# A change to a kernel

A Trainium2 kernel in Tile. Each change is traced through the code before it is run; then its result is given, and at the end why.

## The inputs

From the reference program:

~~~python
D_MODEL = 2048
BATCH = 1
SEQ = 256
DEPTH = 1
MEM_LEN = 256
HEAD_DIM = 128
GLA_HEADS = 4
GLA_DK = 64
GLA_DV = 128
GLA_LOWRANK = 16
GLA_TAU = 16.0
GLA_CHUNK = 64
NSA_HEADS = 8
NSA_KV_HEADS = 2
NSA_DK = HEAD_DIM
CMP_LEN = 32
CMP_STRIDE = 16
CMP_HIDDEN = 256
SEL_LEN = 64
SEL_TOPK = 16
WINDOW = 512
MEM_HEADS = 4
MEM_DK = HEAD_DIM
D_MIX = GLA_HEADS * GLA_DV + NSA_HEADS * NSA_DK + MEM_HEADS * MEM_DK
D_FF = 5632
MACARON_W = 0.5
QBLK = 128
ROPE_THETA = 10000.0
EPS = 1e-6
NEG_INF = -1e30
TINY = 1e-30
FORCE_SCORE = 1e4
IN_SIZES = (GLA_HEADS * GLA_DK, GLA_HEADS * GLA_DK, GLA_HEADS * GLA_DV, GLA_HEADS * GLA_DV, GLA_LOWRANK,
            NSA_HEADS * NSA_DK) + (NSA_KV_HEADS * NSA_DK,) * 6 + (NSA_HEADS * 3, MEM_HEADS * MEM_DK)
D_IN = sum(IN_SIZES)
kernel_name = 'hybrid_gla_nsa_memx_macaron'
~~~

The reference program's inputs, by name, type and shape:

~~~text
x: float32 [1, 256, 2048]
mem: float32 [1, 256, 2048]
positions: int32 [1, 256]
ffn1_norm: float32 [1, 2048]
ffn1_w_gate: float32 [1, 2048, 5632]
ffn1_w_up: float32 [1, 2048, 5632]
ffn1_w_down: float32 [1, 5632, 2048]
mix_norm: float32 [1, 2048]
w_in: float32 [1, 2048, 4648]
gla_w_a: float32 [1, 16, 256]
gla_b_a: float32 [1, 256]
gla_o_norm: float32 [1, 128]
nsa_q_norm: float32 [1, 128]
nsa_k_norm: float32 [1, 3, 128]
nsa_cmp_pos_k: float32 [1, 32, 128]
nsa_cmp_w1_k: float32 [1, 4096, 256]
nsa_cmp_w2_k: float32 [1, 256, 128]
nsa_cmp_pos_v: float32 [1, 32, 128]
nsa_cmp_w1_v: float32 [1, 4096, 256]
nsa_cmp_w2_v: float32 [1, 256, 128]
mem_in_norm: float32 [1, 2048]
w_mem_kv: float32 [1, 2048, 1024]
mem_q_norm: float32 [1, 128]
mem_k_norm: float32 [1, 128]
w_out: float32 [1, 2048, 2048]
ffn2_norm: float32 [1, 2048]
ffn2_w_gate: float32 [1, 2048, 5632]
ffn2_w_up: float32 [1, 2048, 5632]
ffn2_w_down: float32 [1, 5632, 2048]
final_norm: float32 [1, 2048]
~~~

## The kernel

This version passes the check below. Parts that the changes do not touch are left out, as marked.

~~~python
import math
from contextlib import ExitStack
import numpy as np
import concourse.bass as bass
import concourse.bacc as _bacc
import concourse.tile as tile
from concourse import mybir
from concourse.bass_utils import run_bass_kernel_spmd
F32 = mybir.dt.float32
F32R = mybir.dt.float32r
BF16 = mybir.dt.bfloat16
I32 = mybir.dt.int32
# ... lines 13 to 17 left out
D = 2048
# ... lines 19 to 38 left out
def _inv2pi_pieces():
# ... lines 40 to 44 left out
    for i in range(5):
# ... lines 46 to 48 left out
        out.append(float(top) * 2.0 ** (shift - 100))
    return out
PIECES = _inv2pi_pieces()
WIN = {
    "agq": [(1536, 1552), (4112, 4136), (0, 256)],
    "gkks": [(256, 512), (3088, 3344)],
    "gv": [(512, 1024)],
    "gr": [(1024, 1536)],
    "kcvc": [(2576, 3088)],
    "kwvs": [(3600, 3856), (3344, 3600)],
# ... lines 59 to 70 left out
KEPT, N_KEPT = _places(("sel", 32), ("mqn", 128), ("mkn", 128), ("gon", 128),
                       ("cmask", 32), ("wab", 256), ("posk", 32), ("posv", 32), ("w2k", 256), ("w2v", 256))
# ... lines 73 to 77 left out
def _gla_levels():
# ... lines 79 to 82 left out
    for o, s in enumerate((64, 32, 16, 8, 4, 2, 1)):
        blk = tok // s
        start = blk * s
        odd = blk % 2 == 1
        t9[o] = np.where(odd, (src >= start) & (src <= tok), (src > tok) & (src < start + s))
# ... lines 88 to 92 left out
def _layout(a):
# ... lines 94 to 109 left out
    def put(name, v):
        dst, (off, n) = next((arr, where[name]) for arr, where in ((gains, GAINS), (kept, KEPT), (early, EARLY))
                             if name in where)
        dst[:v.shape[0], off:off + n] = v
# ... lines 114 to 120 left out
    put("mqn", bc(a["mem_q_norm"][0]))
    put("mkn", bc(a["mem_k_norm"][0]))
# ... lines 123 to 128 left out
    put("wab", np.concatenate([a["gla_w_a"][0], a["gla_b_a"][0][None]], 0))
# ... lines 130 to 137 left out
    o["ident"] = np.eye(128, dtype=np.float32)
    t9, mk = _gla_levels()
    o["lev"] = np.ascontiguousarray(t9.transpose(1, 0, 2)).reshape(128, 9 * 128)
    o["lmask"] = np.ascontiguousarray(mk.transpose(1, 0, 2)).reshape(128, 8 * 128)
# ... lines 142 to 150 left out
    o["wout"] = _chunks(a["w_out"][0], 512)
# ... lines 152 to 156 left out
def _body(tc, A):
# ... lines 158 to 162 left out
    p_t16 = mk("t16", 4)
    P, sizes = {}, {}
    stages = ExitStack()
    def stage(name, sb, ps):
# ... lines 167 to 169 left out
        for n, b in ps.items():
            P[n] = stages.enter_context(tc.tile_pool(name=name + n, bufs=b, space=PSUM, reuse_waits="tile"))
        for n, kind in sb.items():
# ... lines 173 to 178 left out
    def mbank():
        return psum("px", "px")
    def tbank():
        return psum("pt" if "pt" in P else "px", "pt")
    def obank():
        return psum("po" if "po" in P else "px", "po")
    def sbuf(pool, name, dt, n=None):
# ... lines 186 to 193 left out
    def t512(name="t"):
        return sbuf("wk", name, F32)
# ... lines 196 to 201 left out
    def f(ap):
        return ap.bitcast(F32)
    ident = const.tile([128, 128], F32, name="ident")
    kept = const.tile([128, N_KEPT], F32, name="kept")
    gains = const.tile([128, N_GAINS], F32, name="gains")
    nc.sync.dma_start(gains, A["gains"])
    C = {n: kept[:, o:o + w] for n, (o, w) in KEPT.items()}
    C.update({n: gains[:, o:o + w] for n, (o, w) in GAINS.items()})
    identb = const.tile([128, 128], BF16, name="identb")
    maskb = const.tile([128, 2, 128], BF16, name="maskb")
    lmask = const.tile([128, 8, 128], U8, name="lmask")
    neghalf = const.tile([128, 1], F32, name="neghalf")
    pool.memset(neghalf, -0.5)
    levb = const.tile([128, 128], F32R, name="levb")
    cosg = {n: const.tile([128, 2, 128], F32, name="c" + n) for n in ("qn", "kn1", "kn2")}
    sing = {n: const.tile([128, 2, 128], F32, name="s" + n) for n in ("qn", "kn1", "kn2")}
    cosg["kn0"] = const.tile([128, 1, 128], F32, name="ckn0")
    sing["kn0"] = const.tile([128, 1, 128], F32, name="skn0")
    acc = keep.tile([128, 2, D], F32, name="acc")
    stage("f1", FFN_SB, FFN_PS)
    warm = t512("warm").bitcast(BF16)[:, :512]
    dve.memset(warm, 0.0)
    act.activation(small(1, "first"), neghalf, AF.Identity)
    pw = obank()
    for i in range(WARM):
        pe.matmul(pw, warm[:, :128], warm, start=i == 0, stop=i == WARM - 1)
    done = {}
    def split(r, parts=1):
        n = r.shape[1]
        h, l = hi(n), lo(n)
        for i in range(parts):
            sl = slice(i * n // parts, (i + 1) * n // parts)
# ... lines 234 to 242 stand in the diff
        n = src.shape[1]
        r = raw(n)
        for i in range(parts):
            sl = slice(i * n // parts, (i + 1) * n // parts)
            nc.sync.dma_start(r[:, sl], src[:, sl])
        h, l = split(r, parts)
        return h.rearrange("p (k n) -> p k n", k=2), l.rearrange("p (k n) -> p k n", k=2)
    def mm3(out, ah, al, wh, wl, first, last):
        pe.matmul(out, ah, wh, start=first, stop=False)
        pe.matmul(out, ah, wl, start=False, stop=False)
        return pe.matmul(out, al, wh, start=False, stop=last)
    def mmchunk(banks, ah, al, k0, w, first, last):
        h, l = w
        n = h.shape[2]
        for kk, t in ((0, 0), (1, 0), (0, 1), (1, 1)) if first else ((0, 0), (0, 1), (1, 0), (1, 1)):
            sl = slice(t * 128, t * 128 + 128)
            done["pe"] = mm3(banks[t][:, :n], ah[:, k0 + kk, sl], al[:, k0 + kk, sl], h[:, kk], l[:, kk],
                             first and kk == 0, last and kk == 1)
    def product(banks, ah, al, src, before=None, parts=1):
        for c in range(8):
            if before:
                before(c)
            mmchunk(banks, ah, al, 2 * c, chunk(src[c], parts if c == 0 else 1), c == 0, c == 7)
    def t16(name, dt=F32R):
        return p_t16.tile([128, 16, 256], dt, name=name, tag="t16")
    def rstd(ss, inv_n, n, np_=128):
        y = small(n, "y")[:np_]
        pool.tensor_scalar(y, ss, inv_n, EPS, op0=ALU.mult, op1=ALU.add)
        pool.tensor_tensor(y, y, neghalf[:np_].to_broadcast([np_, n]), op=ALU.pow)
        return y
    def scaled_split(dh, dl, src, g):
        act.activation(dh, src, AF.Identity, scale=g)
        dve.scalar_tensor_tensor(dl, src, g, f(dh), op0=ALU.mult, op1=ALU.subtract)
    def transposed(j, g, th, tl, ks=range(4)):
        for k in ks:
            if k % 2 == 0:
                pt = (tbank() if "pt" in P else bank()).rearrange("p (k t) -> p k t", k=2)
            b = 4 * j + k
            for t in range(2):
                pe.transpose(pt[:, k % 2, t * 128:t * 128 + 128], acc[:, t, b * 128:b * 128 + 128], ident)
            scaled_split(th[:, b], tl[:, b], pt[:, k % 2], g[:, b:b + 1])
    def square_acc(ss, j):
        for t in range(2):
            junk = t512("sq")
# ... lines 287 to 291 left out
    def combine(th, tl):
        sh, sl = t16("sh"), t16("sl")
        x = {}
        def whole(n, k0, t0):
            x[n] = raw().rearrange("p (k t) -> p k t", k=8)
            q = (slice(None), slice(k0, k0 + 8), slice(t0, t0 + 128))
            dve.tensor_add(x[n], f(th[q]), f(tl[q]))
        def put(i, n, op, a, b):
# ... lines 300 to 303 left out
            act.activation(h, x[n], AF.Copy)
# ... lines 305 to 310 left out
        return (sh, sl), lambda *at: steps.get(at, lambda: None)()
    def ffn(name, th, tl, r, after, before=lambda i: None, by_rows=None, plain=()):
        wg, wu, wd = A[name + "g"], A[name + "u"], A[name + "d"]
        rr = lambda t: r[:, t:t + 1]
        def hidden(g, gh, gl, t):
            pt = tbank().rearrange("p (k t) -> p k t", k=4)
            for k in range(4):
                pe.transpose(pt[:, k], g[:, k * 128:k * 128 + 128], ident)
            sl = slice(t * 128, t * 128 + 128)
            act.activation(gh[:, :, sl], pt, AF.Copy)
            dve.tensor_sub(gl[:, :, sl], pt, f(gh[:, :, sl]))
        def hidden_tiles(last=False):
            if last:
                x = t16("gl").rearrange("p (a k) t -> p a k t", a=4)
# ... lines 325 to 327 left out
        def add(j, t, pd):
            a = acc[:, t, j * 512:j * 512 + 512]
            dve.scalar_tensor_tensor(a, pd, 0.5, a, op0=ALU.mult, op1=ALU.add)
        def first_slab():
            pg, pu = [bank(), bank()], [bank(), bank()]
            s4, made = combine(th, tl)
            def in_gate(c):
                before(c)
                made("gate", c)
            def in_up(c):
                made("up", c)
                before(("up", c))
                if c == 7:
                    for t in range(2):
                        st = t512("sil")
                        act.activation(st, pg[t], AF.Silu, scale=rr(t))
                        sil.append(st)
            sil, gs = [], []
            product(pg, th, tl, wg[0], in_gate, 2)
            product(pu, th, tl, wu[0], in_up)
            for t in range(2):
                g = t512("g")
                dve.scalar_tensor_tensor(g, pu[t], rr(t), sil[t], op0=ALU.mult, op1=ALU.mult)
                gs.append(g)
            return s4, gs
        def down_fill(s, g2, j):
            cs = []
            def fill(t, pd=None):
                if not cs:
                    cs.extend(chunk(wd[j, 2 * s + i]) for i in range(2))
                pd = pd or mbank()
                sl = slice(t * 128, t * 128 + 128)
                for i, (h, l) in enumerate(cs):
                    for kk in range(2):
                        b = 2 * i + kk
                        mm3(pd, g2[0][:, b, sl], g2[1][:, b, sl], h[:, kk], l[:, kk], b == 0, b == 3)
                add(j, t, pd)
            return [lambda pd=None: fill(0, pd), lambda pd=None: fill(1, pd)]
        def slab(s, s4, work, sevens):
            sh, sl = (v.rearrange("p (q a) (b t) -> p q (a b) t", q=4, b=2) for v in s4)
            tok = slice(0, 128), slice(128, 256)
            A_ = lambda half, t: lambda b: (th[:, b + 8 * half, tok[t]], tl[:, b + 8 * half, tok[t]])
# ... lines 370 to 372 left out
            def times(n, left, u, w, first, last):
                if first and n not in banks:
                    banks[n] = mbank() if n == "x22" and sevens else bank()
# ... lines 376 to 378 left out
            def behind():
                for w in work.pop(steps[0], ()):
                    w()
                before((s, steps[0]))
# ... lines 383 to 385 left out
            def quarter(u):
                b12, b11, b21, b22 = (raw() for _ in range(4))
# ... lines 388 to 407 left out
            if sevens:
                p1, u2, d12, d22 = (t512("c") for _ in range(4))
                act.activation(p1, banks["p1"], AF.Copy)
# ... lines 411 to 414 left out
            for u in range(sevens, 4):
                b11, b12, b21, b22 = quarter(u)
                for half, g, v in ((0, b11, b12), (1, b21, b22)):
                    last = u == 3 and half == 1
                    for x, top, bottom in ((g, "p2", "p4"), (v, "q3", "x22")):
                        w = halves(x)
                        times(top, A_(half, 0), u, w, u == half == 0, last)
                        times(bottom, A_(half, 1), u, w,
                              half == 0 and u == (sevens if bottom == "x22" else 0), last)
                        behind()
            if not sevens:
                gs = []
                for t, (g, v) in enumerate((("p2", "q3"), ("p4", "x22"))):
                    y, z = t512("c"), t512("c")
                    act.activation(y, banks[g], AF.Silu, scale=rr(t))
                    dve.scalar_tensor_tensor(z, banks[v], rr(t), y, op0=ALU.mult, op1=ALU.mult)
                    gs.append(z)
# ... lines 432 to 435 left out
            dve.scalar_tensor_tensor(d12, d12, rr(0), p1, op0=ALU.mult, op1=ALU.mult)
# ... lines 437 to 439 left out
            dve.scalar_tensor_tensor(d22, d22, rr(1), u2, op0=ALU.mult, op1=ALU.mult)
            return [d12, d22]
        s4, gs = first_slab()
        for s in range(1, SLABS):
# ... lines 444 to 446 left out
            work = {at: [lambda t=t, gs=gs, g2=g2: hidden(gs[t], *g2, t)] for t, at in enumerate(turns)}
            n = len(fills) - (LATE if s == SLABS - 1 else 0)
            for at, w in zip(places, fills[:n]):
                work.setdefault(at, []).append(w)
# ... lines 451 to 453 left out
        for i, w in enumerate(fills[n:]):
# ... lines 455 to 457 left out
        for j in range(4):
            pd = [bank(), bank()]
            if by_rows and j == 3:
                cs = [chunk(wd[j, 2 * s + i]) for i in range(2)]
                for t in range(2):
                    sl = slice(t * 128, t * 128 + 128)
                    for i, (h, l) in enumerate(cs):
                        for kk in range(2):
                            b = 2 * i + kk
                            mm3(pd[t], g2[0][:, b, sl], g2[1][:, b, sl], h[:, kk], l[:, kk], b == 0, b == 3)
                    add(j, t, pd[t])
                    by_rows(t)
                continue
            for i in range(2):
                mmchunk(pd, *g2, 2 * i, chunk(wd[j, 2 * s + i]), i == 0, i == 1)
            for t in range(2):
                add(j, t, pd[t])
            after(j)
    hh, hl = t16("hh"), t16("hl")
    r1 = keep.tile([128, 2], F32, name="r1")
    ssx = keep.tile([128, 2, 4], F32, name="ssx")
    def load_x(c):
        r = t512("xT").rearrange("p (k t) -> p k t", k=2)
        nc.sync.dma_start(r, A["xT"][c])
        for k in range(2):
            b = 2 * c + k
            scaled_split(hh[:, b], hl[:, b], r[:, k], C["g1"][:, b:b + 1])
    def load_acc(j):
        sl = slice(j * 512, j * 512 + 512)
        nc.sync.dma_start(acc[:, :, sl], A["x"][:, :, sl])
    def constants():
        nc.sync.dma_start(kept, A["kept"])
        dve.tensor_copy(identb, ident)
        r = raw(1024)
        nc.sync.dma_start(r, A["lmask"])
        dve.tensor_copy(lmask.rearrange("p l t -> p (l t)"), r)
    def rotary():
        early = b4("early")[:, :N_EARLY]
        nc.sync.dma_start(early, A["early"])
        C.update({n: early[:, o:o + w] for n, (o, w) in EARLY.items()})
        posi = sbuf("ev", "posi", I32, 3)
        nc.sync.dma_start(posi, A["pos"])
        posf = small(3, "posf")
        yield
        dve.tensor_copy(posf, posi)
        for i in range(2):
            dve.tensor_copy(maskb[:, i], C["tri"])
        rots = b4("rot"), b4("rot")
# ... lines 506 to 508 left out
        dve.tensor_tensor(ang, C["inv"].unsqueeze(1).to_broadcast([128, 3, 64]),
                          posf.unsqueeze(2).to_broadcast([128, 3, 64]), op=ALU.mult)
# ... lines 511 to 513 left out
        yield
        def frac(dst, src):
            dve.tensor_scalar_add(q2, src, MAGIC)
            dve.tensor_scalar_add(q2, q2, -MAGIC)
            dve.tensor_sub(dst, src, q2)
        for part, n in ((f(ah), 5), (al, 4)):
            for i in range(n):
                dve.tensor_scalar_mul(q1, part, PIECES[i])
                frac(q1, q1)
                dve.tensor_add(tot, tot, q1)
                yield
# ... lines 525 to 527 left out
        yield
        act.activation(sn, tot, AF.Sin, scale=6.283185)
        act.activation(cs, q1, AF.Sin, scale=6.283185)
        for n in cosg:
            t0, nt = (2, 1) if n == "kn0" else (0, 2)
            for half in range(2):
                sl = slice(64 * half, 64 * half + 64)
                g = C[n][:, sl].unsqueeze(1).to_broadcast([128, nt, 64])
                dve.tensor_tensor(cosg[n][:, :, sl], cs[:, t0:t0 + nt], g, op=ALU.mult)
                dve.tensor_tensor(sing[n][:, :, sl], sn[:, t0:t0 + nt], g, op=ALU.mult)
            dve.tensor_scalar_mul(sing[n][:, :, 64:], sing[n][:, :, 64:], -1.0)
            yield
    def norm_mem():
        for t in range(2):
            for i in range(2):
                r = raw()
                nc.sync.dma_start(r, A["mem"][:, t, i * 1024:i * 1024 + 1024])
# ... lines 545 to 549 left out
    def norm_and_turn1(j):
        square_acc(ss1, j)
        transposed(j, C["mixg"], st1["h"], st1["l"])
    def after1(j):
        if j == 0:
            st1["h"], st1["l"] = t16("xh"), t16("xl")
        if j < 3:
            norm_and_turn1(j)
    def before1(at):
        if at in range(8):
            load_x(at)
        elif at[0] == "up":
            c = at[1]
            if c == 0:
                nc.sync.dma_start(ident, A["ident"])
# ... lines 565 to 570 left out
        elif at == (2, 10):
            constants()
        elif at == (3, 10):
# ... lines 574 to 576 left out
    r2, rm, r2q, r2n = (keep.tile([128, 2], F32, name=n) for n in ("r2", "rm", "r2q", "r2n"))
    def turn_last(c, ss, g, th, tl):
        if c in (1, 2):
            with behind_products():
                transposed(3, g, th, tl, range(2 * c - 2, 2 * c))
        if c == 4:
            with behind_products():
                square_acc(ss, 3)
    last_sums = []
    def last_of_ffn1(c):
        turn_last(c, ss1, C["mixg"], xh, xl)
        if c == 5:
            with behind_products():
                last_sums.extend((finish_ss(ss1), finish_ss(ssm)))
        if c == 7:
            with behind_products():
                dve.tensor_copy(r2, last_sums[0])
                dve.tensor_copy(rm, last_sums[1])
                dve.tensor_scalar_mul(r2q, r2, 0.125)
                dve.tensor_scalar_mul(r2n, r2, -1.0)
    def proj(name, before=None):
# ... lines 598 to 603 stand in the diff
    own = P["own"]
    sa, sb = (t16(n, F32).rearrange("p k t -> p (k t)") for n in ("sa", "sb"))
    part = lambda x, i, n: x[:, i * 512:i * 512 + n]
    lev = b4("lev", F32R).rearrange("p (l t) -> p l t", l=8)
    lab = b4("la", F32R)
    rot = rotary()
    def first_of_mix(c):
        last_of_ffn1(c)
        next(rot, None)
        if c == 5:
            load_levels()
    def load_levels():
        for dst, sl in ((lev.rearrange("p l t -> p (l t)"), slice(0, 1024)), (levb, slice(1024, 1152))):
            r = raw(sl.stop - sl.start)
            nc.sync.dma_start(r, A["lev"][:, sl])
            act.activation(dst, r, AF.Copy)
    b = proj("agq", first_of_mix)
    ga = own.tile([128, 2, 17], F32, name="ga")
    dve.memset(ga, 1.0)
    gates = own.tile([128, 56], F32, name="gates")[:, :48].rearrange("p (t n) -> p t n", t=2)
    gqk = [part(sa, t, 512) for t in range(2)]
    for t in range(2):
        s = r2[:, t:t + 1]
        scaled(ga[:, t, :16], b[t][:, :16], s)
        act.activation(gates[:, t], b[t][:, 16:40], AF.Exp, scale=r2n[:, t:t + 1])
        scaled(gqk[t][:, :256], b[t][:, 40:296], r2q[:, t:t + 1])
# ... lines 630 to 655 stand in the diff
    for t in range(2):
        s = r2[:, t:t + 1]
        scaled(gqk[t][:, 256:], b[t][:, :256], s)
        ks[t] = ev("ks", 256)
        scaled(ks[t], b[t][:, 256:], s)
    def headnorm(v, nh, np_=128):
        sq, ss = t512("sqh")[:np_, :nh * 128], small(nh, "ssh")[:np_]
        dve.tensor_mul(sq, v, v)
        dve.tensor_reduce(ss, sq.rearrange("p (h d) -> p h d", h=nh), op=ALU.add, axis=AX.X)
        return rstd(ss, 1.0 / 128, nh, np_)
    def roped(v, nh, n, t, np_=128):
        rs = headnorm(v, nh, np_)
        v3 = v.rearrange("p (h d) -> p h d", h=nh)
        a_, b_ = t512("ra")[:np_, :nh * 128], t512("rb")[:np_, :nh * 128]
        a3, b3 = a_.rearrange("p (h d) -> p h d", h=nh), b_.rearrange("p (h d) -> p h d", h=nh)
        bc = lambda tab: tab[:np_, t].unsqueeze(1).to_broadcast([np_, nh, 128])
        dve.tensor_tensor(a3, v3, bc(cosg[n]), op=ALU.mult)
        dve.tensor_tensor(b3, v3, bc(sing[n]), op=ALU.mult)
        dve.tensor_tensor(a3[:, :, :64], a3[:, :, :64], b3[:, :, 64:], op=ALU.add)
        dve.tensor_tensor(a3[:, :, 64:], a3[:, :, 64:], b3[:, :, :64], op=ALU.add)
        dve.tensor_tensor(a3, a3, rs.unsqueeze(2).to_broadcast([np_, nh, 128]), op=ALU.mult)
        return a_
    kT = [own.tile([128, 528], F32, name="kT%d" % g) for g in range(2)]
    def key_tiles(v, n, t, off):
        a_ = roped(v, 2, n, t)
        pt = tbank()
        for g in range(2):
            pe.transpose(pt[:, g * 128:g * 128 + 128], a_[:, g * 128:g * 128 + 128], ident)
        for g in range(2):
            c = off + 272 * t
            act.activation(kT[g][:, c:c + 128], pt[:, g * 128:g * 128 + 128], AF.Copy)
    for t in range(2):
        key_tiles(ks[t], "kn1", t, 0)
    gT = part(sa, 4, 1024).rearrange("p (a h t) -> p a h t", a=2, h=2)
    for t in range(2):
        pt = tbank().rearrange("p (a h t) -> p a h t", a=2, h=2)
        for i in range(2):
            for hp in range(2):
                pe.transpose(pt[:, i, hp], gqk[t][:, i * 256 + hp * 128:i * 256 + hp * 128 + 128], ident)
        for i in range(2):
            act.activation(gT[:, i, :, t * 128:t * 128 + 128], pt[:, i], AF.Copy)
    b = proj("kcvc")
    kcT = b4("kcT").rearrange("p (h t) -> p h t", h=4)
    for t in range(2):
        v = ev("kc")
        scaled(v, b[t], r2[:, t:t + 1])
        pt = tbank().rearrange("p (h t) -> p h t", h=4)
        for i in range(4):
            pe.transpose(pt[:, i], v[:, i * 128:i * 128 + 128], ident)
        act.activation(kcT[:, :, t * 128:t * 128 + 128], pt, AF.Copy)
# ... lines 706 to 754 stand in the diff
        flat = b4("flat").rearrange("p (a g n) -> p a g n", a=32, g=2)
        dve.memset(flat, 0.0)
        for g in range(2):
            src = kcT[:, 2 * i + g]
            win = bass.AP(tensor=src.tensor, offset=src.offset, ap=[list(src.ap[0]), [1, 32], [16, 15]])
            dve.tensor_tensor(flat[:, :, g, :15], win, C["pos" + n].unsqueeze(2).to_broadcast([128, 32, 15]),
                              op=ALU.add)
        flats[n] = flat.rearrange("p a g n -> p a (g n)")
    pcs = {}
    def compress_step(n, c):
        if c == 0:
            pcs[n] = bank()[:, :256]
        r = raw()
        nc.sync.dma_start(r, A["w1" + n][c])
        for p in range(4):
            pe.matmul(pcs[n][32 * p:32 * p + 32], flats[n][:, c * 4 + p], r[:, p * 256:p * 256 + 256],
                      start=c == 0, stop=c == 7, tile_position=(0, 32 * p))
    def spread(n, first):
        def before(c):
            if c % 2 == 1:
                compress_step(n, first + c // 2)
        return before
    def compress(n):
        pc = pcs[n]
        hs = t512("hs")[:, :256]
        act.activation(hs, pc, AF.Copy)
        pc = mbank()
        for j in range(2):
            pe.matmul(pc[:, j * 32:j * 32 + 32], hs[:, j * 128:j * 128 + 128], C["sel"], start=True, stop=True)
        hT, ex = small(64, "hT"), small(64, "exc")
        act.activation(hT, pc[:, :64], AF.Copy)
        act.activation(ex, pc[:, :64], AF.Exp, scale=-1.0)
        dve.tensor_scalar_add(ex, ex, 1.0)
        dve.reciprocal(ex, ex)
        dve.tensor_mul(hT, hT, ex)
        w2 = C["w2" + n]
        pc = mbank()
        if n == "k":
            for j in range(2):
                pe.matmul(pc[:32, :128], hT[:, j * 32:j * 32 + 32], w2[:, j * 128:j * 128 + 128],
                          start=j == 0, stop=j == 1)
            kv = t512("kv")[:32, :128]
            act.activation(kv, pc[:32, :128], AF.Copy)
            a_ = roped(kv, 1, "kn0", 0, 32)
            pt = tbank()
            pe.transpose(pt[:, :32], a_, ident[:32, :32])
            for g in range(2):
                act.activation(kT[g][:, 256:272], pt[:, g * 16:g * 16 + 16], AF.Copy)
        else:
            for g in range(2):
                for j in range(2):
                    pe.matmul(pc[:16, g * 128:g * 128 + 128], hT[:, j * 32 + g * 16:j * 32 + g * 16 + 16],
# ... lines 807 to 818 stand in the diff
        scaled(xg, b[t], r2[:, t:t + 1])
        act.activation(ex, b[t], AF.Exp, scale=r2n[:, t:t + 1])
        dve.tensor_scalar_add(ex, ex, 1.0)
        dve.reciprocal(ex, ex)
        dve.tensor_mul(xg, xg, ex)
# ... lines 824 to 830 stand in the diff
            pe.matmul(p3[:, h], at[t][:, h], gv[:, t, h * 128:h * 128 + 128], start=True, stop=t == 0)
            if t == 1:
                pe.matmul(p3[:, h], at[2][:, h], gv[:, 0, h * 128:h * 128 + 128], start=False, stop=True)
        ov = t512("ov")
        ovs.append(ov)
        act.activation(ov, pb, AF.Copy)
        rs = headnorm(ov, 4)
# ... lines 838 to 856 stand in the diff
        scaled(v, b[t][:, :256], s)
        scaled(vsw[:, 0, t], b[t][:, 256:], s)
        key_tiles(v, "kn2", t, 128)
    b = proj("vw", spread("v", 4))
    for t in range(2):
        scaled(vsw[:, 1, t], b[t][:, :256], r2[:, t:t + 1])
    compress("v")
    SC = 128.0 ** -0.5
    def queries(g):
        b = proj("q%d" % g)
        qT = b4("qT").rearrange("p (h t) -> p h t", h=4)
        for t in range(2):
            v = ev("qv")
            scaled(v, b[t], r2[:, t:t + 1])
            a_ = roped(v, 4, "qn", t)
            pt = tbank().rearrange("p (h t) -> p h t", h=4)
            for h in range(4):
                pe.transpose(pt[:, h], a_[:, h * 128:h * 128 + 128], ident)
            act.activation(qT[:, :, t * 128:t * 128 + 128], pt, AF.Copy)
        return qT
# ... lines 877 to 888 stand in the diff
        def scores(i):
            t, h = divmod(i, 4)
            q = qT[:, h, t * 128:t * 128 + 128]
            if h == 0:
                scm[t] = small(64, "scm").rearrange("p (h n) -> p h n", h=4)
            b = bs[i] = [mbank() for _ in range(t + 1)]
            if t == 0:
                pe.matmul(b[0][:, :272], q, kT[g][:, :272], start=True, stop=False)
                pe.matmul(b[0][:, :256], identb, mb, start=False, stop=True)
            else:
                pe.matmul(b[0][:, :272], q, kT[g][:, :272], start=True, stop=True)
                pe.matmul(b[1][:, :256], q, kT[g][:, 272:], start=True, stop=False)
                pe.matmul(b[1][:, :256], identb, mb, start=False, stop=True)
        def softmax(i):
            t, h = divmod(i, 4)
            nb = t + 1
            hd = 4 * g + h
            b = bs[i]
            m = small(2, "m")
# ... lines 908 to 914 left out
            e = es[i] = t512("e").rearrange("p (b c k) -> p b c k", b=2, c=2)
            sums = small(4, "sums").rearrange("p (b c) -> p b c", b=2)
            for c in range(nb):
                for br in range(2):
                    act.activation(e[:, br, c], b[c][:, br * 128:br * 128 + 128], AF.Exp, bias=nm[:, br:br + 1],
                                   scale=SC, accum_out=sums[:, br, c:c + 1])
                if c == 0:
                    act.activation(scm[t][:, h], b[0][:, 256:272], AF.Copy, scale=SC)
# ... lines 923 to 931 left out
        def apply(i):
            t, h = divmod(i, 4)
# ... lines 934 to 937 left out
            pt = tbank().rearrange("p (b c t) -> p b c t", b=2, c=2)
            for br in range(2):
                for c in range(nb):
                    pe.transpose(pt[:, br, c], e[:, br, c], ident)
            pT = t512("pT").rearrange("p (b c t) -> p b c t", b=2, c=2)
            act.activation(pT[:, :, :nb], pt[:, :, :nb], AF.Copy)
# ... lines 944 to 949 left out
        def compressed(t):
            sc = scm[t]
            cm = C["cmask"][:, t * 16:t * 16 + 16].unsqueeze(1).to_broadcast([128, 4, 16])
            neg = small(16, "neg")
            dve.tensor_scalar(neg, C["cmask"][:, t * 16:t * 16 + 16], -NEG, NEG, op0=ALU.mult, op1=ALU.add)
            dve.tensor_tensor(sc, sc, cm, op=ALU.mult)
            dve.tensor_tensor(sc, sc, neg.unsqueeze(1).to_broadcast([128, 4, 16]), op=ALU.add)
            m = small(4, "mc")
            dve.tensor_reduce(m, sc, op=ALU.max, axis=AX.X)
            dve.tensor_tensor(sc, sc, m.unsqueeze(2).to_broadcast([128, 4, 16]), op=ALU.subtract)
            act.activation(sc, sc, AF.Exp)
            dve.tensor_tensor(sc, sc, cm, op=ALU.mult)
            w = small(4, "wc")
            dve.tensor_reduce(w, sc, op=ALU.add, axis=AX.X)
            dve.tensor_scalar_max(w, w, 1e-30)
            dve.reciprocal(w, w)
            gc = gates[:, t].rearrange("p (h b) -> p h b", b=3)[:, 4 * g:4 * g + 4, 0]
            dve.tensor_mul(w, w, gc)
            dve.tensor_tensor(sc, sc, w.unsqueeze(2).to_broadcast([128, 4, 16]), op=ALU.mult)
            pt = tbank()
            for h in range(4):
                pe.transpose(pt[:16, h * 128:h * 128 + 128], sc[:, h], ident)
            pcT = t512("pcT")
            act.activation(pcT[:16], pt[:16], AF.Copy)
            for h in range(4):
# ... lines 975 to 986 stand in the diff
            rs = headnorm(v, 4)
# ... lines 988 to 999 stand in the diff
        for c in range(4):
            r = raw().rearrange("p (k t) -> p k t", k=4)
            nc.sync.dma_start(r, A["memT"][c])
            h = hi().rearrange("p (k t) -> p k t", k=4)
            l = lo().rearrange("p (k t) -> p k t", k=4)
# ... lines 1005 to 1014 stand in the diff
                bs[i] = mbank()[:, :256]
                pe.matmul(bs[i], mT[0][:, h, t * 128:t * 128 + 128], mT[1][:, h], start=True, stop=True)
            def softmax(i):
                m, sums = small(1, "mm"), small(1, "ms")
                dve.tensor_reduce(m, bs[i], op=ALU.max, axis=AX.X)
                dve.tensor_scalar_mul(m, m, -SC)
                e = es[i] = t512("em")[:, :256]
                act.activation(e, bs[i], AF.Exp, bias=m, scale=SC, accum_out=sums)
                dve.reciprocal(sums, sums)
                dve.tensor_scalar_mul(e, e, sums)
            def apply(i):
                h, t = divmod(i, 2)
                if i % 4 == 0:
                    pm2 = b4("pmT").rearrange("p (h c t) -> p h c t", h=2, c=2)
                    pmT[h], pmT[h + 1] = pm2[:, 0], pm2[:, 1]
                pt = tbank()
                for c in range(2):
# ... lines 1032 to 1048 stand in the diff
        square_acc(ss2, j)
# ... lines 1050 to 1056 stand in the diff
        if zh is None:
            zh, zl = t16("zh"), t16("zl")
        if j < 3:
            norm_and_turn2(j)
    r3 = keep.tile([128, 2], F32, name="r3")
    def before2(at):
        if at in range(8):
            turn_last(at, ss2, C["g2"], zh, zl)
        if at == 5:
            with behind_products():
                last_sums[:] = [finish_ss(ss2)]
        if at == 7:
            with behind_products():
                dve.tensor_copy(r3, last_sums[0])
    stage("f2", FFN_SB, FFN_PS)
    ss3 = keep.tile([128, 2, 4], F32, name="ss3")
    gfin = []
    def after2(j):
        if j == 0:
            gfin.append(t16("gfin", F32).rearrange("p k t -> p (k t)")[:, :D])
            nc.sync.dma_start(gfin[0], bass.AP(tensor=A["fin"].tensor, offset=A["fin"].offset, ap=[[0, 128], [1, D]]))
        square_acc(ss3, j)
        sl = slice(j * 512, j * 512 + 512)
        dve.tensor_tensor(acc[:, :, sl], acc[:, :, sl], gfin[0][:, sl].unsqueeze(1).to_broadcast([128, 2, 512]),
                          op=ALU.mult)
    def finish(t):
        a = acc[:, t, 1536:]
        junk = t512("sq")
# ... lines 1085 to 1089 left out
        for j in range(4):
            sl = slice(j * 512, j * 512 + 512)
# ... lines 1092 to 1095 left out
            if j % 2:
                sl = slice(j * 512 - 512, j * 512 + 512)
                nc.sync.dma_start(A["y"][:, t, sl], acc[:, t, sl])
# ... lines 1099 to 1101 left out
def kernel(**inputs):
    arrays = _layout({k: np.asarray(v) for k, v in inputs.items()})
    nc = _bacc.Bacc("TRN2", target_bir_lowering=False, num_devices=1)
    A = {n: nc.dram_tensor(n, v.shape, mybir.dt.from_np(v.dtype), kind="ExternalInput").ap()
         for n, v in arrays.items()}
    A["y"] = nc.dram_tensor("y", (128, 2, D), F32, kind="ExternalOutput").ap()
    with tile.TileContext(nc) as tc:
        _body(tc, A)
# ... lines 1110 to 1112 left out
~~~

## The check

Each version is built for the chip and then run in the instruction-level simulator with its race detector on. The run must end, and the outputs must be finite and agree with the reference within bounds. A version can fail by a data race, a semaphore race, a deadlock, NaN or inf, wrong values, a read of memory that it has not written, or a refusal by the build. The simulator fills memory that was never written with NaN and refuses most reads of bytes that still belong to an earlier tile. Tile gives a tile its slot at its first write; tiles of one tag take their slots in the order in which the code first writes them, while other ready work may be reordered; a deadlock over slots is found when the kernel is built.

## Change 1, to the kernel above

~~~diff
--- before.py
+++ after.py
@@ -234,9 +234,9 @@
             done["act"] = act.activation(h[:, sl], r[:, sl], AF.Copy)
             done["dve"] = dve.tensor_sub(l[:, sl], r[:, sl], f(h[:, sl]))
         return h, l
-    def behind_products():
+    def behind_products(*engines):
         ex = ExitStack()
-        for i in done.values():
+        for i in [done[e] for e in engines or done]:
             ex.enter_context(tc.issue_after(getattr(i, "ins", i)))
         return ex
     def chunk(src, parts=1):
@@ -598,6 +598,18 @@
         b = [bank(), bank()]
         product(b, xh, xl, A["win_" + name], before)
         return b
+    def placed(*tasks):
+        tasks = dict(tasks)
+        def before(c):
+            if c in tasks:
+                with behind_products("pe"):
+                    tasks[c]()
+        return before
+    def both(*hooks):
+        def before(c):
+            for h in hooks:
+                h(c)
+        return before
     def scaled(dst, src, s):
         act.activation(dst, src, AF.Identity, scale=s)
     stage("mix", MIX_SB, MIX_PS)
@@ -630,26 +642,28 @@
     dve.tensor_scalar_add(gates, gates, 1.0)
     dve.reciprocal(gates, gates)
     gaT = own.tile([128, 256], F32, name="gaT")
-    pt = tbank()
-    for t in range(2):
-        pe.transpose(pt[:17, t * 128:t * 128 + 128], ga[:, t], ident)
-    act.activation(gaT[:17], pt[:17, :256], AF.Copy)
     la = []
-    xs, ex = (t512(n).rearrange("p (t d) -> p t d", t=2) for n in ("xs", "ex"))
-    for t in range(2):
-        pa = mbank()[:, :256]
-        pe.matmul(pa, gaT[:17, t * 128:t * 128 + 128], C["wab"][:17], start=True, stop=True)
-        act.activation(xs[:, t], pa, AF.Copy)
-    dve.scalar_tensor_tensor(ex, xs, -1.0, xs, op0=ALU.mult, op1=ALU.min)
-    act.activation(ex, ex, AF.Exp)
-    act.activation(ex, ex, AF.Ln, bias=1.0)
-    dve.scalar_tensor_tensor(xs, xs, 0.0, ex, op0=ALU.min, op1=ALU.subtract)
-    for t in range(2):
-        lah, lal = part(lab, t, 256), lab[:, t * 512 + 256:t * 512 + 512]
-        act.activation(lah, xs[:, t], AF.Copy)
-        dve.tensor_sub(lal, xs[:, t], f(lah))
-        la.append((lah, lal))
-    b = proj("gkks", lambda c: next(rot, None))
+    def turn_ga():
+        pt = tbank()
+        for t in range(2):
+            pe.transpose(pt[:17, t * 128:t * 128 + 128], ga[:, t], ident)
+        act.activation(gaT[:17], pt[:17, :256], AF.Copy)
+    def log_decay():
+        xs, ex = (t512(n).rearrange("p (t d) -> p t d", t=2) for n in ("xs", "ex"))
+        for t in range(2):
+            pa = mbank()[:, :256]
+            pe.matmul(pa, gaT[:17, t * 128:t * 128 + 128], C["wab"][:17], start=True, stop=True)
+            act.activation(xs[:, t], pa, AF.Copy)
+        dve.scalar_tensor_tensor(ex, xs, -1.0, xs, op0=ALU.mult, op1=ALU.min)
+        act.activation(ex, ex, AF.Exp)
+        act.activation(ex, ex, AF.Ln, bias=1.0)
+        dve.scalar_tensor_tensor(xs, xs, 0.0, ex, op0=ALU.min, op1=ALU.subtract)
+        for t in range(2):
+            lah, lal = part(lab, t, 256), lab[:, t * 512 + 256:t * 512 + 512]
+            act.activation(lah, xs[:, t], AF.Copy)
+            dve.tensor_sub(lal, xs[:, t], f(lah))
+            la.append((lah, lal))
+    b = proj("gkks", both(lambda c: next(rot, None), placed((1, turn_ga), (3, log_decay))))
     for _ in rot:
         pass
     ks = [None, None]
@@ -706,49 +720,54 @@
     at = [part(sb, i, 512).rearrange("p (h t) -> p h t", h=4) for i in range(3)]
     far = part(sa, 2, 512).rearrange("p (h a t) -> p h a t", h=2, a=2)
     SIZES = [64, 32, 16, 8, 4, 2, 1]
-    for t in range(2):
-        pool.memset(at[t], 0.0)
+    decs = {}
+    def levels(t, hp):
+        if hp == 0:
+            pool.memset(at[t], 0.0)
+        hsl = slice(hp * 128, hp * 128 + 128)
+        tsl = slice(t * 128, t * 128 + 128)
+        dec = decs[t, hp] = part(sb, 3 + 2 * hp, 1024).rearrange("p (l t) -> p l t", l=8)
+        for half in range(2):
+            pb = mbank()
+            tm = lev[:, 4 * half:4 * half + 4].rearrange("p l t -> p (l t)")
+            pe.matmul(pb, la[t][0][:, hsl], tm, start=True, stop=False)
+            pe.matmul(pb, la[t][1][:, hsl], tm, start=False, stop=t == 0 or half == 0)
+            if t == 1 and half == 1:
+                pe.matmul(pb[:, 384:], la[t][0][:, hsl], levb, start=False, stop=False)
+                pe.matmul(pb[:, 384:], la[t][1][:, hsl], levb, start=False, stop=True)
+            act.activation(dec[:, 4 * half:4 * half + 4], pb.rearrange("p (l t) -> p l t", l=4), AF.Exp)
+        for pl, s in enumerate(SIZES):
+            for odd in range(2):
+                dv = dec[:, pl].rearrange("p (b o s) -> p b o s", o=2, s=s)[:, :, odd]
+                sv = gT[:, 1 - odd, hp, tsl].rearrange("p (b o s) -> p b o s", o=2, s=s)[:, :, odd]
+                dve.tensor_tensor(dv, dv, sv, op=ALU.mult)
+        dve.tensor_tensor(far[:, hp, t], dec[:, 7], gT[:, 1 - t, hp, tsl], op=ALU.mult)
+    def decayed(t, hp):
+        dec = decs[t, hp]
+        tsl = slice(t * 128, t * 128 + 128)
+        for i0 in range(0, 8, 4):
+            pbs = [mbank().rearrange("p (l t) -> p l t", l=4) for h in range(2)]
+            for li in range(4):
+                i = i0 + li
+                for h in range(2):
+                    ps = slice(64 * h, 64 * h + 64)
+                    if i == 7:
+                        lhs, rhs = gT[ps, 1, hp, tsl], gT[ps, 0, hp, tsl]
+                    else:
+                        lhs = rhs = dec[ps, i]
+                    pe.matmul(pbs[h][:, li], lhs, rhs, start=True, stop=True)
+            for h in range(2):
+                for li in range(4):
+                    dve.copy_predicated(at[t][:, 2 * hp + h], lmask[:, i0 + li], pbs[h][:, li])
+    def far_products():
+        pbs = [mbank() for h in range(2)]
         for hp in range(2):
-            hsl = slice(hp * 128, hp * 128 + 128)
-            tsl = slice(t * 128, t * 128 + 128)
-            dec = part(sb, 3 + 2 * hp, 1024).rearrange("p (l t) -> p l t", l=8)
-            for half in range(2):
-                pb = mbank()
-                tm = lev[:, 4 * half:4 * half + 4].rearrange("p l t -> p (l t)")
-                pe.matmul(pb, la[t][0][:, hsl], tm, start=True, stop=False)
-                pe.matmul(pb, la[t][1][:, hsl], tm, start=False, stop=t == 0 or half == 0)
-                if t == 1 and half == 1:
-                    pe.matmul(pb[:, 384:], la[t][0][:, hsl], levb, start=False, stop=False)
-                    pe.matmul(pb[:, 384:], la[t][1][:, hsl], levb, start=False, stop=True)
-                act.activation(dec[:, 4 * half:4 * half + 4], pb.rearrange("p (l t) -> p l t", l=4), AF.Exp)
-            for pl, s in enumerate(SIZES):
-                for odd in range(2):
-                    dv = dec[:, pl].rearrange("p (b o s) -> p b o s", o=2, s=s)[:, :, odd]
-                    sv = gT[:, 1 - odd, hp, tsl].rearrange("p (b o s) -> p b o s", o=2, s=s)[:, :, odd]
-                    dve.tensor_tensor(dv, dv, sv, op=ALU.mult)
-            dve.tensor_tensor(far[:, hp, t], dec[:, 7], gT[:, 1 - t, hp, tsl], op=ALU.mult)
-            for i0 in range(0, 8, 4):
-                pbs = [mbank().rearrange("p (l t) -> p l t", l=4) for h in range(2)]
-                for li in range(4):
-                    i = i0 + li
-                    for h in range(2):
-                        ps = slice(64 * h, 64 * h + 64)
-                        if i == 7:
-                            lhs, rhs = gT[ps, 1, hp, tsl], gT[ps, 0, hp, tsl]
-                        else:
-                            lhs = rhs = dec[ps, i]
-                        pe.matmul(pbs[h][:, li], lhs, rhs, start=True, stop=True)
-                for h in range(2):
-                    for li in range(4):
-                        dve.copy_predicated(at[t][:, 2 * hp + h], lmask[:, i0 + li], pbs[h][:, li])
-    pbs = [mbank() for h in range(2)]
-    for hp in range(2):
+            for h in range(2):
+                ps = slice(64 * h, 64 * h + 64)
+                pe.matmul(pbs[h][:, hp * 128:hp * 128 + 128], far[ps, hp, 0], far[ps, hp, 1], start=True, stop=True)
         for h in range(2):
-            ps = slice(64 * h, 64 * h + 64)
-            pe.matmul(pbs[h][:, hp * 128:hp * 128 + 128], far[ps, hp, 0], far[ps, hp, 1], start=True, stop=True)
-    for h in range(2):
-        act.activation(at[2].rearrange("p (a b) t -> p a b t", b=2)[:, :, h],
-                       pbs[h][:, :256].rearrange("p (a t) -> p a t", a=2), AF.Copy)
+            act.activation(at[2].rearrange("p (a b) t -> p a b t", b=2)[:, :, h],
+                           pbs[h][:, :256].rearrange("p (a t) -> p a t", a=2), AF.Copy)
     vcmp = own.tile([16, 2, 128], F32, name="vcmp")
     flats = {}
     def flatten(i, n):
@@ -807,12 +826,14 @@
                               w2[:, j * 128:j * 128 + 128], start=j == 0, stop=j == 1)
             act.activation(vcmp.rearrange("p g d -> p (g d)"), pc[:16, :256], AF.Copy)
     flatten(0, "k")
-    b = proj("gv", spread("k", 0))
+    lv, dc = (lambda i: lambda: levels(*divmod(i, 2))), (lambda i: lambda: decayed(*divmod(i, 2)))
+    b = proj("gv", both(spread("k", 0), placed((1, lv(0)), (3, lv(1)), (4, dc(0)), (5, lv(2)), (6, dc(1)),
+                                               (7, lv(3)))))
     gv = part(sa, 6, 1024).rearrange("p (t d) -> p t d", t=2)
     for t in range(2):
         scaled(gv[:, t], b[t], r2[:, t:t + 1])
     flatten(1, "v")
-    b = proj("gr", spread("k", 4))
+    b = proj("gr", both(spread("k", 4), placed((1, dc(2)), (3, dc(3)), (4, far_products))))
     sgr = part(sa, 0, 1024).rearrange("p (t d) -> p t d", t=2)
     for t in range(2):
         xg, ex = ev("xg"), t512("exg")
@@ -824,7 +845,7 @@
         dve.tensor_tensor(sgr[:, t].rearrange("p (h d) -> p h d", h=4), xg.rearrange("p (h d) -> p h d", h=4),
                           C["gon"].unsqueeze(1).to_broadcast([128, 4, 128]), op=ALU.mult)
     ovs = []
-    for t in range(2):
+    def gla_out(t):
         pb = mbank()
         p3 = pb.rearrange("p (h d) -> p h d", h=4)
         for h in range(4):
@@ -838,19 +859,22 @@
         o3 = ov.rearrange("p (h d) -> p h d", h=4)
         dve.tensor_tensor(o3, o3, rs.unsqueeze(2).to_broadcast([128, 4, 128]), op=ALU.mult)
         dve.tensor_mul(ov, ov, sgr[:, t])
-    oh, ol = t16("oh"), t16("ol")
+    oh = ol = None
     def put_heads(src, k0, t):
         sl = slice(t * 128, t * 128 + 128)
         act.activation(oh[:, k0:k0 + 4, sl], src, AF.Copy)
         dve.tensor_sub(ol[:, k0:k0 + 4, sl], src, f(oh[:, k0:k0 + 4, sl]))
-    for t in range(2):
+    def turn_out(t):
+        nonlocal oh, ol
+        if t == 0:
+            oh, ol = t16("oh"), t16("ol")
         pt = tbank().rearrange("p (h t) -> p h t", h=4)
         for h in range(4):
             pe.transpose(pt[:, h], ovs[t][:, h * 128:h * 128 + 128], ident)
         put_heads(pt, 0, t)
-    compress("k")
     vsw = b4("vsw").rearrange("p (b c d) -> p b c d", b=2, c=2)
-    b = proj("kwvs", spread("v", 0))
+    b = proj("kwvs", both(spread("v", 0), placed((1, lambda: gla_out(0)), (2, lambda: gla_out(1)),
+                                                 (4, lambda: turn_out(0)), (5, lambda: turn_out(1)))))
     for t in range(2):
         s = r2[:, t:t + 1]
         v = ev("kw", 256)
@@ -877,12 +901,14 @@
     def pipelined(n, scores, softmax, apply):
         scores(0)
         softmax(0)
+        yield
         for i in range(n):
             if i + 1 < n:
                 scores(i + 1)
             apply(i)
             if i + 1 < n:
                 softmax(i + 1)
+            yield
     def nsa_group(g, qT):
         mb = maskb.rearrange("p b t -> p (b t)")
         scm, po, bs, es = {}, {}, {}, {}
@@ -975,12 +1001,14 @@
                 sl = slice(h * 128, h * 128 + 128)
                 pe.matmul(po[t][:, sl], vcmp[:, g], pcT[:16, sl], start=False, stop=h == 3)
             put_heads(po[t].rearrange("p (h t) -> p h t", h=4), 4 + 4 * g, t)
-        pipelined(8, scores, softmax, apply)
+        for _ in pipelined(8, scores, softmax, apply):
+            pass
     q0 = queries(0)
     q1 = queries(1)
     nsa_group(0, q0)
     mT = [b4("mT").rearrange("p (h t) -> p h t", h=4)]
     def mem_heads(b, rr, g, dst):
+        vs = []
         for t in range(2):
             v = ev("mh")
             scaled(v, b[t], rr[:, t:t + 1])
@@ -988,12 +1016,16 @@
             v3 = v.rearrange("p (h d) -> p h d", h=4)
             dve.tensor_tensor(v3, v3, rs.unsqueeze(2).to_broadcast([128, 4, 128]), op=ALU.mult)
             dve.tensor_tensor(v3, v3, g.unsqueeze(1).to_broadcast([128, 4, 128]), op=ALU.mult)
-            pt = tbank().rearrange("p (h t) -> p h t", h=4)
-            for h in range(4):
-                pe.transpose(pt[:, h], v3[:, h], ident)
-            act.activation(dst[:, :, t * 128:t * 128 + 128], pt, AF.Copy)
+            vs.append(v3)
+        def turn():
+            for t in range(2):
+                pt = tbank().rearrange("p (h t) -> p h t", h=4)
+                for h in range(4):
+                    pe.transpose(pt[:, h], vs[t][:, h], ident)
+                act.activation(dst[:, :, t * 128:t * 128 + 128], pt, AF.Copy)
+        return turn
     b = proj("mq")
-    mem_heads(b, r2, C["mqn"], mT[0])
+    turn_mem = mem_heads(b, r2, C["mqn"], mT[0])
     nsa_group(1, q1)
     for i in range(2):
         b = [bank(), bank()]
@@ -1005,10 +1037,16 @@
             for k in range(4):
                 scaled_split(h[:, k], l[:, k], r[:, k], C["memg"][:, 4 * c + k:4 * c + k + 1])
             for e in range(2):
+                if (c, e) == (1, 0):
+                    with behind_products("pe"):
+                        turn_mem()
                 mmchunk(b, h, l, 2 * e, chunk(A["wmem"][i, 2 * c + e]), c == e == 0, c == 3 and e == 1)
+                if i == 1 and c > 0:
+                    with behind_products("pe"):
+                        next(mem_attention, None)
         if i == 0:
             mT.append(b4("mT").rearrange("p (h t) -> p h t", h=4))
-            mem_heads(b, rm, C["mkn"], mT[1])
+            turn_mem = mem_heads(b, rm, C["mkn"], mT[1])
             pmT, bs, es = {}, {}, {}
             def scores(i):
                 h, t = divmod(i, 2)
@@ -1032,17 +1070,27 @@
                     pe.transpose(pt[:, c * 128:c * 128 + 128], es[i][:, c * 128:c * 128 + 128], ident)
                 act.activation(pmT[h][:, :, t * 128:t * 128 + 128],
                                pt[:, :256].rearrange("p (c t) -> p c t", c=2), AF.Copy)
-            pipelined(8, scores, softmax, apply)
+            mem_attention = pipelined(8, scores, softmax, apply)
         else:
             mv = b4("mv").rearrange("p (t d) -> p t d", t=2)
             for t in range(2):
                 scaled(mv[:, t], b[t], rm[:, t:t + 1])
-    for h in range(4):
+    def mem_out(h):
         po = mbank()[:, :256]
         for c in range(2):
             pe.matmul(po, mv[:, c, h * 128:h * 128 + 128], pmT[h][:, c], start=c == 0, stop=c == 1)
         act.activation(oh[:, 12 + h], po, AF.Copy)
         dve.tensor_sub(ol[:, 12 + h], po, f(oh[:, 12 + h]))
+    def mem_end(c):
+        if 1 <= c <= 4:
+            with behind_products("pe"):
+                next(mem_attention, None)
+        if c == 5:
+            for _ in mem_attention:
+                pass
+            with behind_products("pe"):
+                for h in range(4):
+                    mem_out(h)
     ss2 = keep.tile([128, 2, 4], F32, name="ss2")
     zh = zl = None
     def norm_and_turn2(j):
@@ -1050,7 +1098,7 @@
         transposed(j, C["g2"], zh, zl)
     for j in range(4):
         pd = [bank(), bank()]
-        product(pd, oh, ol, A["wout"][j])
+        product(pd, oh, ol, A["wout"][j], mem_end if j == 0 else None)
         for t in range(2):
             a = acc[:, t, j * 512:j * 512 + 512]
             dve.tensor_add(a, pd[t], a)
~~~

### Trace

**1. Hunks in order.**
- `behind_products(*engines)`: picks entries of `done`; no buffer.
- `placed`, `both`: hooks for `before(c)`.
- `turn_ga`, `log_decay`: `gaT`, `xs`, `ex`, `lab`, one `tbank()` and two `mbank()`, now at c=1 and c=3 of `gkks`.
- `levels`, `decayed`, `far_products`: `sb`, `far`, `at`, PSUM from `mbank()`, now inside `gv` and `gr`.
- `gv` and `gr` hooks: combine `spread("k", …)` with the tasks.
- `gla_out`, `turn_out`: `ovs`, `oh`, `ol`, now inside `kwvs`. The line `compress("k")` is deleted in this hunk.
- `pipelined` becomes a generator; `nsa_group` drains it.
- `mem_heads` returns `turn`; `mem_attention` is stepped in the `wmem` loop and in `mem_end`.
- `mem_out` moves to c=5 of the first `wout` product.

**2. `behind_products`.** With no argument, `engines or done` iterates over the keys of `done`, and `done[e]` gives the same three values as before. With `"pe"`, it takes `done["pe"]`, set by `mmchunk` in the chunk before. The edge falls on later TensorE instructions only, toward an already traced one. Closed.

**3. `gkks` tasks.** `ga` is complete before `proj("gkks", …)`. At c=1 `turn_ga` writes `gaT[:17]`; at c=3 `log_decay` reads it and appends two pairs to `la`. The first reader of `la` is `levels(0,0)` at c=1 of `gv`. The tuple order in `both` leaves `rot` stepping as before. `rot` is also drained afterwards by `for _ in rot`. The names resolve.

**4. Decay buffers.** `decs[t, hp]` is `part(sb, 3 + 2 * hp, 1024)`, so t=0 and t=1 share bytes for one `hp`. Does `levels` overwrite one before `decayed` has read it?
- In `gv`: c=1 gives lv(0) = (0,0); c=3 gives lv(1) = (0,1); c=4 gives dc(0), reading (0,0); c=5 gives lv(2) = (1,0), the same bytes after dc(0); c=6 gives dc(1), reading (0,1); c=7 gives lv(3) = (1,1), after dc(1).
- In `gr`: c=1 gives dc(2), c=3 dc(3), c=4 `far_products`.

Every overwrite is traced after its readers, and the tracked dependencies order it. `pool.memset(at[t], 0.0)` runs at `hp == 0`, before either `decayed` for that t. `far[:, hp, t]` has all four pieces written by lv(3), before `far_products`.

**5. `sa` regions.** `gv` writes parts 6 and 7, `gT` holds 4 and 5, `far` holds 2, and `sgr` writes 0 and 1 after `gr`. Parts 0 and 1 held `gqk`, whose last readers are the transposes into `gT`, earlier. No region is reused too soon.

**6. GLA output.** `gla_out(0)` and `gla_out(1)` at c=1,2 of `kwvs` read `at[0..2]`, `gv` and `sgr`, all written by then. `turn_out(0)` at c=4 allocates `oh, ol` through `nonlocal`, and `put_heads` reads those same names of `_body`. `turn_out(1)` at c=5 reads `ovs[1]`. The later `put_heads` calls of `nsa_group` come after this allocation. Holding two `ov` tiles across several chunks costs `wk` slots, whose count is in left-out lines.

**7. The deleted `compress("k")`.** Where does the call go? The calls left in the printed code and in the added lines are `compress("v")` after `proj("vw", …)` and nothing for "k". The `kwvs` hook holds `spread("v", 0)`, two `gla_out` and two `turn_out`. The `gv` and `gr` hooks hold `spread("k", 0)` and `spread("k", 4)`, which call only `compress_step`; that accumulates `pcs["k"]` and does no more. A moved call would have to appear as an added line, and there is none.

What did that call alone write? In the `n == "k"` branch: `act.activation(kT[g][:, 256:272], pt[:, g * 16:g * 16 + 16], AF.Copy)`.

The other writer of `kT` is `key_tiles`, at `c = off + 272 * t`, width 128:
- "kn1", off 0: columns 0..127 and 272..399.
- "kn2", off 128: columns 128..255 and 400..527.

Together 0..255 and 272..527. Columns 256..271 of both `kT[0]` and `kT[1]` have no writer, and no memset covers them.

**8. The readers.** `nsa_group(0, q0)` begins with `scores(0)`: t=0, h=0, so `pe.matmul(b[0][:, :272], q, kT[g][:, :272], start=True, stop=False)`. The moving operand takes columns 256..271 on all 128 partitions. A middle trip i=3 (t=0) does the same, and i=7 (t=1) reads `kT[g][:, :272]` again. Then `act.activation(scm[t][:, h], b[0][:, 256:272], AF.Copy, scale=SC)` carries the result into `compressed(t)`. The mask multiply there could not clean a NaN, and some columns are valid for later tokens anyway.

`own` is a pool of the mix stage, opened after the f1 stage. Its bytes either belonged to an f1 tile or were never written. In both cases these bytes lack a write under `kT`, so the matmul is a read of unwritten or foreign memory. No wait can help, because no producer exists.

**9. Memory attention.** The generator yields 1 + 8 = 9 times. The i=1 loop calls `next` at c=1..3, e=0,1: six. `mem_end` calls it at c=1..4: four. The tenth gets None, and c=5 drains. `mem_out` at `before(5)` writes `oh[:, 12..15]`; the product first reads block 12 at c=6 (`k0 = 12`). `turn_mem` at (1,0) of i=0 turns the queries, and at (1,0) of i=1 the keys, just before the first `next`. Order holds.

**10. Slots.** `mv` is now written while `mT[0]`, `mT[1]` and both `pmT` tiles are live: five `b4` tiles. If `b4` had four, `mv` would wait for `scores(7)`, which stands behind `wout` matmuls needing banks that `mv` frees. The counts of `b4` and of `bank()` are left out, so this cycle is a possibility only. Likewise `gv` now holds `lev`, `lab`, `kcT` and `flat` together, four tiles.

**11. Weighing.** A slot deadlock at build would come first, but no printed count supports it. The missing writer of `kT[g][:, 256:272]` is certain on every schedule and is met at the first NSA score matmul. A NaN further on would be only its consequence. The forecast is a failure by reading memory not written.

Verdict before the run: it reads memory that it has not written, or goes out of bounds (chance of passing: 3 in 100).

### Result

The version read memory that it had not written, or went out of bounds.

~~~text
RuntimeError: Attempt to read data for sbuf tensor kT0_6477 (id: 1172) accessed memory that's potentially conflicting with
  - l_5828 (line 186, 
~~~

## Trying a fix

Step 7 found this fault and step 8 its reader. The message's `kT0_6477` is `kT[0]`, whose columns 256..271 lost their writer with `compress("k")`; `l_5828` names an earlier `l` tile on those bytes. The message is cut after `line 186, `.

~~~diff
--- before.py
+++ after.py
@@ -873,4 +873,5 @@
             pe.transpose(pt[:, h], ovs[t][:, h * 128:h * 128 + 128], ident)
         put_heads(pt, 0, t)
+    compress("k")
     vsw = b4("vsw").rearrange("p (b c d) -> p b c d", b=2, c=2)
     b = proj("kwvs", both(spread("v", 0), placed((1, lambda: gla_out(0)), (2, lambda: gla_out(1)),
~~~

The call stands after `gr`, whose hook completes `pcs["k"]`, and before `kwvs`, so both `kT` tiles get columns 256..271 and the bank of "k" can be freed before "v" takes one. All moved tasks stay moved. The remaining risk is a second fault that this one hid later in the simulation, or a shortage of `wk` slots or banks with the restored call, whose counts are not printed. A pass is somewhat likelier than not. Chance of passing: 66 in 100.

The patched version passed the check.

The simulator run confirms that the missing call was the fault; the patched version was not run on a chip. The patch cures: the compressed keys are computed again and every moved task stays moved. It gives up only the chance of placing this call in a product's hook, such as that of `kwvs`, where `pcs["k"]` would hold its bank longer.

## Why change 1 failed

The rule comes from the check's text: most reads of memory that the version has not written, or of bytes that still belong to an earlier tile, are refused. Before the change, the straight-line call `compress("k")` stood after all eight steps of `pcs["k"]` and before `nsa_group(0, q0)`, so the gap was filled before its first reader.

A chip would be harmed too (not run). It has no such check, so the scores in `b[0][:, 256:272]`, copied to `scm`, would come from stale data and enter the softmax in `compressed`.

The trace in hindsight. The forecast was right, by the true cause. Step 7 decided it, and step 8 followed it to the reader and allowed for foreign bytes; both hold. Step 10 rested on left-out pool counts and left two doubts about `b4` slots; step 6 left one about `wk` slots. The patched version keeps those lines and passes, so the build found no slot deadlock in them. The pass also bears out the reordered `levels` and `decayed`, and the ten `next` calls against nine yields, as far as the simulator goes.

To carry over. When straight-line code is turned into deferred tasks, list every deleted call and find it again among the added lines. For one that is missing, subtract its writes from the tile and see whether a later read spans the gap.
